# Tail of the feed-forward down-projection: the last two output tiles finished on the vector engine from a reloaded partial sum, with the final slot computed in two column halves

A Trainium2 kernel in raw Bass, reviewed for correctness before it was run.

## The reference

~~~python
import jax, jax.numpy as jnp
from jax import lax
import numpy as np
D_MODEL = 2048
BATCH = 1
SEQ = 512
DEPTH = 1
SB_HEADS = 8
SB_HEAD_DIM = 128
SB_WIDTH = SB_HEADS * SB_HEAD_DIM
SB_BLOCK = 128
HG_HEADS = 8
HG_KEY_DIM = 128
HG_VAL_DIM = 128
HG_K_WIDTH = HG_HEADS * HG_KEY_DIM
HG_V_WIDTH = HG_HEADS * HG_VAL_DIM
HG_CHUNK = 64
IN_COLS = 3 * SB_WIDTH + 2 * HG_K_WIDTH + 2 * HG_V_WIDTH + 2 * D_MODEL
D_FF = 5632
CONV_WIDTH = 3
EPS = 1e-6
kernel_name = "hybrid_stickbreaking_hgrn2_convffn"
def rmsnorm(x, g):
    xf = x.astype(jnp.float32)
    y = xf * lax.rsqrt(jnp.mean(xf * xf, axis=-1, keepdims=True) + EPS)
    return (y * g.astype(jnp.float32)).astype(x.dtype)
def split_heads(a, n_heads):
    b, s, w = a.shape
    return a.reshape(b, s, n_heads, w // n_heads).transpose(0, 2, 1, 3)
def merge_heads(a):
    b, h, s, d = a.shape
    return a.transpose(0, 2, 1, 3).reshape(b, s, h * d)
def stick_breaking_attention(q, k, v):
    seq = q.shape[2]
    scale = SB_HEAD_DIM ** -0.5
    outs = []
    for blk in range(seq // SB_BLOCK):
        t0, t1 = blk * SB_BLOCK, (blk + 1) * SB_BLOCK
        qb = q[:, :, t0:t1].astype(jnp.float32)
        kb = k[:, :, :t1].astype(jnp.float32)
        z = jnp.einsum('bhtd,bhsd->bhts', qb, kb) * scale
        t_idx = t0 + jnp.arange(SB_BLOCK)[:, None]
        s_idx = jnp.arange(t1)[None, :]
        strict = s_idx < t_idx
        log_keep = jnp.where(strict, jax.nn.log_sigmoid(-z), 0.0)
        later = lax.cumsum(log_keep, axis=3, reverse=True) - log_keep
        log_w = jnp.where(strict, jax.nn.log_sigmoid(z) + later, -jnp.inf)
        w = jnp.exp(log_w)
        outs.append(jnp.einsum('bhts,bhsd->bhtd', w, v[:, :, :t1].astype(jnp.float32)))
    return jnp.concatenate(outs, axis=2).astype(v.dtype)
def hgrn2_chunkwise(q, k, v, log_f):
    b_, h_, seq, dk = q.shape
    dv = v.shape[-1]
    n_chunks = seq // HG_CHUNK
    def to_chunks(a):
        return jnp.moveaxis(a.astype(jnp.float32).reshape(b_, h_, n_chunks, HG_CHUNK, a.shape[-1]), 2, 0)
    qc, kc, vc, gc = to_chunks(q), to_chunks(k), to_chunks(v), to_chunks(log_f)
    causal = jnp.tril(jnp.ones((HG_CHUNK, HG_CHUNK), dtype=bool))[:, :, None]
    def step(state, inp):
        qi, ki, vi, gi = inp
        b = jnp.cumsum(gi, axis=2)
        o_inter = jnp.einsum('bhtd,bhde->bhte', qi * jnp.exp(b), state)
        diff = b[:, :, :, None, :] - b[:, :, None, :, :]
        decay = jnp.exp(jnp.where(causal, diff, -jnp.inf))
        scores = jnp.einsum('bhtd,bhsd,bhtsd->bhts', qi, ki, decay)
        o_intra = jnp.einsum('bhts,bhse->bhte', scores, vi)
        b_last = b[:, :, -1:, :]
        k_dec = ki * jnp.exp(b_last - b)
        new_state = jnp.exp(b_last[:, :, 0, :])[..., None] * state + jnp.einsum('bhsd,bhse->bhde', k_dec, vi)
        return new_state, o_inter + o_intra
    state0 = jnp.zeros((b_, h_, dk, dv), jnp.float32)
    _, o = lax.scan(step, state0, (qc, kc, vc, gc))
    return jnp.moveaxis(o, 0, 2).reshape(b_, h_, seq, dv)
def causal_depthwise_conv(a, w, bias):
    seq = a.shape[1]
    a_pad = jnp.pad(a, ((0, 0), (CONV_WIDTH - 1, 0), (0, 0)))
    out = bias
    for j in range(CONV_WIDTH):
        out = out + w[j] * a_pad[:, j:j + seq]
    return out
def setup_inputs(seed: int = 0) -> dict:
    key = jax.random.key(seed)
    ks = jax.random.split(key, 16)
    f32 = jnp.float32
    nrm = lambda k, shape, s: jax.random.normal(k, shape, f32) * s
    return {
        "x": nrm(ks[0], (BATCH, SEQ, D_MODEL), 1.0),
        "g_mix": 1.0 + nrm(ks[1], (DEPTH, D_MODEL), 0.02),
        "w_in": nrm(ks[2], (DEPTH, D_MODEL, IN_COLS), D_MODEL ** -0.5),
        "g_q": 1.0 + nrm(ks[3], (DEPTH, SB_HEAD_DIM), 0.02),
        "g_k": 1.0 + nrm(ks[4], (DEPTH, SB_HEAD_DIM), 0.02),
        "lb_logits": nrm(ks[5], (DEPTH + 1, HG_K_WIDTH), 0.5),
        "g_hg_out": 1.0 + nrm(ks[6], (DEPTH, HG_VAL_DIM), 0.02),
        "p_a": nrm(ks[7], (DEPTH, SB_WIDTH, D_MODEL), SB_WIDTH ** -0.5),
        "p_b": nrm(ks[8], (DEPTH, HG_V_WIDTH, D_MODEL), HG_V_WIDTH ** -0.5),
        "w_o": nrm(ks[9], (DEPTH, D_MODEL, D_MODEL), D_MODEL ** -0.5),
        "g_ffn": 1.0 + nrm(ks[10], (DEPTH, D_MODEL), 0.02),
        "w_up": nrm(ks[11], (DEPTH, D_MODEL, 2 * D_FF), D_MODEL ** -0.5),
        "conv_w": nrm(ks[12], (DEPTH, CONV_WIDTH, 2 * D_FF), CONV_WIDTH ** -0.5),
        "conv_b": nrm(ks[13], (DEPTH, 2 * D_FF), 0.02),
        "w_down": nrm(ks[14], (DEPTH, D_FF, D_MODEL), D_FF ** -0.5),
    }
def reference(x, g_mix, w_in, g_q, g_k, lb_logits, g_hg_out, p_a, p_b, w_o,
              g_ffn, w_up, conv_w, conv_b, w_down):
    splits = [SB_WIDTH, 2 * SB_WIDTH, 3 * SB_WIDTH,
              3 * SB_WIDTH + HG_K_WIDTH, 3 * SB_WIDTH + 2 * HG_K_WIDTH,
              3 * SB_WIDTH + 2 * HG_K_WIDTH + HG_V_WIDTH,
              3 * SB_WIDTH + 2 * HG_K_WIDTH + 2 * HG_V_WIDTH,
              3 * SB_WIDTH + 2 * HG_K_WIDTH + 2 * HG_V_WIDTH + D_MODEL]
    lower_bounds = jnp.cumsum(jax.nn.softmax(lb_logits.astype(jnp.float32), axis=0), axis=0)
    h = x
    for layer in range(DEPTH):
        u = rmsnorm(h, g_mix[layer])
        proj = u @ w_in[layer]
        sb_q, sb_k, sb_v, hg_q, hg_f, hg_i, hg_og, gate_a, gate_b = jnp.split(proj, splits, axis=-1)
        q = rmsnorm(split_heads(sb_q, SB_HEADS), g_q[layer])
        k = rmsnorm(split_heads(sb_k, SB_HEADS), g_k[layer])
        v = split_heads(sb_v, SB_HEADS)
        y_a = merge_heads(stick_breaking_attention(q, k, v))
        lb = lower_bounds[layer].reshape(1, HG_HEADS, 1, HG_KEY_DIM)
        f = lb + (1.0 - lb) * jax.nn.sigmoid(split_heads(hg_f, HG_HEADS).astype(jnp.float32))
        o_b = hgrn2_chunkwise(jax.nn.silu(split_heads(hg_q, HG_HEADS)), 1.0 - f,
                              split_heads(hg_i, HG_HEADS), jnp.log(f))
        o_b = rmsnorm(o_b, g_hg_out[layer])
        y_b = (merge_heads(o_b) * jax.nn.silu(hg_og.astype(jnp.float32))).astype(h.dtype)
        m = jax.nn.sigmoid(gate_a) * (y_a @ p_a[layer]) + jax.nn.sigmoid(gate_b) * (y_b @ p_b[layer])
        h = h + m @ w_o[layer]
        up = rmsnorm(h, g_ffn[layer]) @ w_up[layer]
        up = causal_depthwise_conv(up, conv_w[layer], conv_b[layer])
        gate, val = jnp.split(up, 2, axis=-1)
        h = h + (jax.nn.silu(gate) * val) @ w_down[layer]
    return h
_drawn_inputs = setup_inputs
def setup_inputs(seed=0):
    import zlib
    import numpy as np
    out = dict(_drawn_inputs(seed))
    spreads = {}
    factors = {'g_mix': 4.102,
     'g_q': 28.393,
     'g_k': 26.674,
     'lb_logits': 2.908,
     'g_hg_out': 8.0,
     'g_ffn': 13.263,
     'conv_b': 13.085}
    for name, (base, spread) in spreads.items():
        noise = np.random.default_rng([zlib.crc32(name.encode()), seed]).standard_normal(out[name].shape)
        drawn = base * np.exp(spread * noise) if base else spread * noise
        out[name] = __import__('jax').numpy.asarray(drawn.astype(out[name].dtype))
    for name, factor in factors.items():
        out[name] = (out[name] * factor).astype(out[name].dtype)
    return out
~~~

## The kernel before

This version passed the check below.

Parts that the change does not touch are left out, as marked.

~~~python
import numpy as np
import concourse.bass as bass
from concourse import mybir
F32 = mybir.dt.float32
F32R = mybir.dt.float32r
I32 = mybir.dt.int32
ALU = mybir.AluOpType
ACT = mybir.ActivationFunctionType
P = 128
SEQ = 512
DM = 2048
KT = DM // P
HEADS = 8
FF = 5632
FT = FF // P
EPS = 1e-6
SCALE = float(P) ** -0.5
MASKED = -(2.0 ** 100)
UK = 8
UC = UK * P
WSLOTS = 4
LEAD = 2
NB = SEQ // P
LEVELS = 7
HEAD_UNITS = 22
HEAD_TILES = 11
HEADS_PER_BODY = 2
BODY1 = HEADS_PER_BODY * HEAD_UNITS
UNITS1 = HEADS * HEAD_UNITS
UNITS2 = 2 * KT
UNITS3 = 2 * KT
GROUP = 4
START2 = UNITS1
START3 = START2 + UNITS2
START4 = START3 + UNITS3
HALF = SEQ // 2
KP = KT // 2
CYCLE = KP + GROUP
RING = 6
SC = 4 * P
WC = 7 * P
GROUPS_F = [[0, 1]] + [list(range(4 * g + 2, 4 * g + 6)) for g in range(10)] + [[FT - 2, FT - 1]]
STAGES, END_STAGES, END = 2, 8, 168
def feed_forward_slots():
    def whole(c, g):
        nonlocal d
        d += 1
        return (c, d - 1, GROUPS_F[g], True, True)
    slots, d = [], 0
    for f in range(FT):
        slots += [("up", f, kp) for kp in range(KP)]
        if 2 <= f < 6:
            slots += [("down", [whole(c, 0), whole(c + 1, 0)]) for c in range(4 * (f - 2), 4 * (f - 1), 2)]
        elif f >= 6:
            slots += [("down", [whole(c, (f - 2) // 4)]) for c in range((f - 2) % 4 * 4, (f - 2) % 4 * 4 + 4)]
    def pair(c):
        nonlocal d
        d += 2
        return [("down", [(c, d - 2, GROUPS_F[10], True, False)]),
                ("down", [(c, d - 2, GROUPS_F[11], False, True), (c + 1, d - 1, GROUPS_F[11], True, False)]),
                ("down", [(c + 1, d - 1, GROUPS_F[10], False, True)])]
    slots += pair(8)
    slots += [("down", [whole(c, 11), whole(c + 1, 11)]) for c in range(0, 8, 2)]
    return slots + pair(10) + pair(12) + pair(14)
TABLE = feed_forward_slots()
SLOTS = len(TABLE)
LOOP0, BODY, LOOPS = 56, 96, 4
LOOP_END = LOOP0 + LOOPS * BODY
UPS = [sum(t[0] == "up" for t in TABLE[:n]) for n in range(SLOTS + 1)]
START_F = [TABLE.index(("up", f, 0)) for f in range(FT)]
assert SLOTS == 528 and TABLE[LOOP0] == ("up", 6, 0) and TABLE[LOOP_END] == ("up", 38, 0)
DOWNS = sorted((d, c) for t in TABLE if t[0] == "down" for c, d, _, _, last in t[1] if last)
assert END == min(part[1] for t in TABLE[START_F[-1] + CYCLE:] for part in t[1])
assert [d for d, c in DOWNS] == list(range((len(GROUPS_F) - 1) * KT + 8))
S4, A12, A22, A11, S1, S3, S2 = range(7)
B21, B22, B11, T1, T3, T2, T4 = range(7)
PRODUCTS = [(A11, B11, 0, 0), (S2, T2, 0, 1), (A12, B21, 1, 0), (S4, B22, 1, 1),
# ... lines 78 to 81 left out
ROW = [0, 512, 896, 1152, 1280]
P_MIX, P_FFN, P_CONV = 0, KT, 2 * KT
P_LB0 = P_CONV + 2 * FT * 4
P_LB1 = P_LB0 + HEADS
P_GQ = P_LB1 + HEADS
P_GK, P_GH = P_GQ + 1, P_GQ + 2
NPAR = P_GQ + 3
EXP_LN_SET, SIGMOID_SET = 6, 2
# ... lines 90 to 98 left out
def build_program(nc, x_t, wstream, wslots, params, out_t):
    gates_dram = nc.dram_tensor("gates_scratch", (KT, 2, P, SEQ), F32, kind="Internal").ap()
    base = (nc.sbuf_base + 63) // 64 * 64
    T = SEQ * 4
# ... lines 103 to 121 left out
    NZ = ROW[4]
# ... lines 123 to 128 left out
    S = sb("S", NB * SEQ, at)
# ... lines 130 to 153 left out
    K = 1024
    ring_at = [0, 7 * K, 14 * K, 21 * K, R1 + 46 * K, R1 + 53 * K]
    w4_raw = [sb(f"w4_raw{j}", WC, a) for j, a in enumerate(ring_at)]
    w4_lo = [sb(f"w4_lo{j}", WC, a, F32R) for j, a in enumerate(ring_at)]
    w4_hi = [sb(f"w4_hi{j}", WC, a + 4 * WC, F32R) for j, a in enumerate(ring_at)]
    VC = 7 * HALF
    kp_at = [R2 + 8 * VC * j for j in range(4)] + [32 * K, R1, R1 + 32 * K, R1 + 14 * K]
    v_hi = [sb(f"v_hi{j}", VC, a, F32R) for j, a in enumerate(kp_at)]
    v_lo = [sb(f"v_lo{j}", VC, a + 4 * VC, F32R) for j, a in enumerate(kp_at)]
    assert 32 * K + 8 * VC + T <= R1 and kp_at[3] + 8 * VC + 4 * T <= R4 and R1 + 64 * K == R2
    vr_at = [R4 - 4 * T, R4 - 2 * T, tile[2]]
    v_raw = [sb(f"v_raw{j}", 2 * SEQ, a) for j, a in enumerate(vr_at)]
    t_raw = sb("t_raw", 4 * HALF, c0)
    assert c0 + 2 * T <= c1
    s_at = [R1 + 28 * K, R1 + 60 * K, R4 - 4 * T, R4 - 2 * T] + [R4 + 2 * T * j for j in range(4)]
    s_hi = [sb(f"s_hi{j}", SEQ, a, F32R) for j, a in enumerate(s_at)]
    s_raw = [sb(f"s_raw{j}", SEQ, a + T) for j, a in enumerate(s_at)]
    s_lo = [sb(f"s_lo{j}", SEQ, a + T, F32R) for j, a in enumerate(s_at)]
    PAD = 2
    a_pad = [sb("a_gate", SEQ + PAD, tile[8]), sb("a_val", SEQ + PAD, tile[8] + T + 32)]
    y_gate, y_val = sb("y_gate", SEQ, tile[10] + 64), sb("y_val", SEQ, tile[11] + 64)
    stage = [sb(f"stage{j}", SEQ, c0 + 64 + T * j) for j in range(STAGES)]
    assert c0 + 64 + STAGES * T <= c1
    stage_end = [sb(f"stage_end{j}", SEQ, R2 + T * j) for j in range(END_STAGES)]
    u_sum, v_sum, g_sum = sb("u_sum", HALF, 28 * K), sb("v_sum", HALF, 29 * K), sb("g_sum", SEQ, 30 * K)
    r_tok4 = sb("r_tok4", SEQ, 46 * K)
    c0 = c1
    ones = sb("ones", P, c0)
    c0 += 4 * P
    par = sb("par", NPAR, c0)
    c0 = (c0 + 4 * NPAR + 31) // 32 * 32
    lb = sb("lb", 4 * HEADS, c0)
    c0 += 16 * HEADS
    gq_s = sb("gq_s", 1, c0)
    wait_cell = sb("wait_cell", 1, c0 + 32)
    first_cell = sb("first_cell", 1, c0 + 64)
    c0 += 96
    assert base + c0 <= nc.sbuf_usable_end
    ntri, nones, nmask = (sb(n, P, tile[j]) for j, n in enumerate(("ntri", "nones", "nmask")))
    bank = [nc.alloc_psum_tensor(f"bank{j}", [P, SEQ], F32) for j in range(8)]
    Z = bank[2:6]
    misc_a, misc_b = bank[6], bank[7]
    BANKS2, BANKS3 = [2, 3, 4, 5], [6, 7]
    sem = nc.alloc_semaphore
# ... lines 198 to 220 left out
    gate_in = [sem(f"gate_in{j}") for j in range(2)]
    gate_sig, m_raw_ready, m_hi_ready, m_ready = (
        sem("gate_sig"), sem("m_raw_ready"), sem("m_hi_ready"), sem("m_ready"))
    xr_in = [sem(f"xr_in{j}") for j in range(2)]
    h_stored = [sem(f"h_stored{j}") for j in range(2)]
    h_sq_ready, v_raw_ready, t_step, t_ready, v_hi_ready, v_ready = (
        sem("h_sq_ready"), sem("v_raw_ready"), sem("t_step"), sem("t_ready"), sem("v_hi_ready"), sem("v_ready"))
    w4_in = [sem(f"w4_in{j}") for j in range(RING)]
    w4_step, w4_sums, w4_hi_ready, w4_ready, slot_done = (
        sem("w4_step"), sem("w4_sums"), sem("w4_hi_ready"), sem("w4_ready"), sem("slot_done"))
    p1_ready, up_out, first_out, a_ready, dve4_step = (
        sem("p1_ready"), sem("up_out"), sem("first_out"), sem("a_ready"), sem("dve4_step"))
    pad_ready, conv_start, conv_ready, silu_ready = (
        sem("pad_ready"), sem("conv_start"), sem("conv_ready"), sem("silu_ready"))
    s_raw_ready, s_hi_ready, s_ready = sem("s_raw_ready"), sem("s_hi_ready"), sem("s_ready")
    down_out = sem("down_out")
    added = [sem(f"added{j}") for j in range(STAGES + END_STAGES)]
    stage_free = sem("stage_free")
    act_step, dve_step = sem("act_step"), sem("dve_step")
    def cols(t, j, n=SEQ):
        return t[:, bass.ds(j * n, n)] if not isinstance(j, int) else t[:, j * n:(j + 1) * n]
    def col(t, j):
        return t[:, bass.ds(j, 1)] if not isinstance(j, int) else t[:, j:j + 1]
    def place(n):
        if isinstance(n, int):
            return n, n % RING, n // RING + 1
        i, c = n
        at_ = LOOP0 + c
        return i * BODY + at_, at_ % RING, i * (BODY // RING) + (at_ // RING + 1)
    def entry(n):
        return TABLE[n] if isinstance(n, int) else TABLE[LOOP0 + n[1]]
    def later(n, k):
        return n + k if isinstance(n, int) else (n[0], n[1] + k)
    def is_up(n):
        return entry(n)[0] == "up"
    def exists(n):
        return not isinstance(n, int) or n < SLOTS
    def ups_before(n):
        return UPS[n] if isinstance(n, int) else n[0] * (UPS[LOOP0 + BODY] - UPS[LOOP0]) + UPS[LOOP0 + n[1]]
    def group_of(n, f):
        return f if isinstance(n, int) else n[0] * 8 + f
    def stage_of(d):
        if d < END:
            return stage[d % STAGES], added[d % STAGES], 16 * (d // STAGES + 1)
        j = (d - END) % END_STAGES
        return stage_end[j], added[STAGES + j], 16 * ((d - END) // END_STAGES + 1)
    def down_of(n, d):
        return d if isinstance(n, int) else n[0] * 32 + d
# ... lines 269 to 276 left out
    LEVEL_AT = {0: (0, 0), 1: (0, 256), 2: (1, 0), 3: (1, 256), 4: (0, 0), 5: (0, 256), 6: (1, 0)}
    ROUND = [(0, 1, 2, 3), (4, 5, 6)]
    with nc.Block() as block:
        @block.sync
        def _(sp_):
            def load_unit(n, slot):
                sp_.dma_start(w_raw[slot][:, :], wstream[n, :, :]
                              if isinstance(n, int) else wstream[bass.ds(n, 1), :, :]
                              .rearrange("o p c -> (o p) c")).then_inc(w_in_slot[slot], 16)
            def load_slot(n, ring):
                sp_.dma_start(w4_raw[ring][:, 0:SC], wslots[n, :, :]
                              if isinstance(n, int) else wslots[bass.ds(n, 1), :, :]
                              .rearrange("o p c -> (o p) c")).then_inc(w4_in[ring], 16)
            XC = KT * SEQ // 8
            sp_.dma_start(par[:, :], params).then_inc(par_in, 16)
            load_unit(0, 0)
            for e in range(8):
                sp_.dma_start(x_in[:, e * XC:(e + 1) * XC], x_t[:, e * XC:(e + 1) * XC]).then_inc(x_arrived[e], 16)
                if e == 2:
                    load_unit(1, 1)
            load_unit(2, 2)
            load_unit(3, 3)
            with sp_.Fori(1, START4 // WSLOTS) as r:
                for slot in range(WSLOTS):
                    sp_.wait_ge(unit_done, r * WSLOTS + (slot + 1))
                    load_unit(r * WSLOTS + slot, slot)
            for n in range(RING):
                sp_.wait_ge(unit_done, WSLOTS + START4 - WSLOTS + min(n, WSLOTS - 1) + 1)
                load_slot(n, n)
            with sp_.Fori(0, SLOTS // RING - 1) as r:
                for ring in range(RING):
                    sp_.wait_ge(slot_done, r * RING + (ring + 1))
                    load_slot(r * RING + (RING + ring), ring)
        @block.gpsimd
        def _(pool):
            n = 0
            def step(ins):
                nonlocal n
                ins.then_inc(const_step, 1)
                n += 1
                pool.wait_ge(const_step, n)
            step(pool.memset(ones[:, :], 1.0))
            step(pool.memset(nones[:, :], -1.0))
            step(pool.memset(nmask[:, :], MASKED))
            step(pool.affine_select(out=ident[:, :], in_=ones[:, :], compare_op=ALU.is_equal, fill=0.0,
                                    base=0, pattern=[[-1, P]], channel_multiplier=1))
            step(pool.affine_select(out=ntri[:, :], in_=nones[:, :], compare_op=ALU.is_ge, fill=0.0,
                                    base=0, pattern=[[-1, P]], channel_multiplier=1))
            step(pool.affine_select(out=nmask[:, :], in_=nmask[:, :], compare_op=ALU.is_ge, fill=0.0,
                                    base=0, pattern=[[-1, P]], channel_multiplier=1))
            for L in range(LEVELS):
                m, g = 1 << L, 64 >> L
# ... lines 329 to 352 left out
                    pool.wait_ge(m_raw_ready, r * 2 + (j - 1))
                    load_gates(r * 2 + j, j)
            for j in range(2):
                pool.wait_ge(m_raw_ready, KT)
                pool.dma_start(xr[j][:, :], x_t[:, j * SEQ:(j + 1) * SEQ]).then_inc(xr_in[j], 16)
            with pool.Fori(0, KT // 2 - 1) as r:
                for j in range(2):
                    pool.wait_ge(tile_out, r * 2 + (2 + TILES3 + j + 1))
                    pool.dma_start(cols(out_t, r * 2 + j), hb[j][:, :]).then_inc(h_stored[j], 16)
                    pool.dma_start(xr[j][:, :], cols(x_t, r * 2 + (j + 2))).then_inc(xr_in[j], 16)
            for j in range(2):
                c = KT - 2 + j
                pool.wait_ge(tile_out, 2 + TILES3 + c + 1)
                pool.dma_start(cols(out_t, c), hb[j][:, :]).then_inc(h_stored[j], 16)
            for j in range(2):
                pool.wait_ge(h_stored[j], 16 * KT // 2)
            pool.sem_inc(stage_free, STAGES)
            seen = 0
            for d, c in DOWNS:
                buf, done, _ = stage_of(d)
                pool.wait_ge(down_out, GROUP + d + 1)
                pool.dma_start(out_t[:, c * SEQ:(c + 1) * SEQ], buf[:, :], accum_op=ALU.add).then_inc(done, 16)
                while seen < (d if d < END else d - END_STAGES + 2):
                    _, done, value = stage_of(seen)
                    pool.wait_ge(done, value)
                    pool.sem_inc(stage_free, 1)
                    seen += 1
            for d in range(seen, len(DOWNS)):
                _, done, value = stage_of(d)
                pool.wait_ge(done, value)
        @block.scalar
        def _(act):
            steps = Steps(act, act_step)
            def split_hi(n, slot, arrived):
                act.wait_ge(w_in_slot[slot], arrived)
                act.wait_ge(unit_done, n + 1)
                act.activation(w_hi[slot][:, :], w_raw[slot][:, :], ACT.Copy).then_inc(w_hi_ready, 1)
            def split_ahead(start, i, body, p):
                q = p + LEAD
                if isinstance(i, int):
                    n = start + i * body + q
                    if WSLOTS <= n < START4:
                        split_hi(n, n % WSLOTS, 16 * (n // WSLOTS + 1))
                else:
                    assert start % WSLOTS == 0 and body % WSLOTS == 0
                    split_hi(i * body + (start + q), q % WSLOTS,
# ... lines 399 to 401 left out
            XC = KT * SEQ // 4
# ... lines 403 to 421 left out
            def load_tables(table_set):
                act.add_instruction(mybir.InstLoadActFuncSet(name=nc.get_next_instruction_name(),
                                                             act_func_set_id=table_set, engine=act.engine))
            def inv_sqrt_start(ready, value, done):
                act.wait_ge(ready, value)
                steps.did(act.activation(rs[:, :], ms[:, :], ACT.Ln))
                steps.wait()
                act.activation(rs[:, :], rs[:, :], ACT.Exp, scale=-0.5).then_inc(done, 1)
            def squares_of(x, hi):
                steps.did(act.activation(sq[:, :], x, ACT.Square))
# ... lines 432 to 515 left out
            YC = GROUP * SEQ
# ... lines 517 to 544 left out
            def hi_kp(i):
                act.wait_ge(t_ready, i + 1)
                act.activation(v_hi[i][:, 0:3 * HALF], v_raw[i % 3][:, 0:3 * HALF], ACT.Copy)
                act.activation(v_hi[i][:, 3 * HALF:VC], t_raw[:, :], ACT.Copy).then_inc(v_hi_ready, 1)
            def hi_slot(n):
                if exists(n):
# ... lines 551 to 553 left out
                    else:
                        act.wait_ge(w4_in[ring], loads * 16)
                    width = WC if is_up(n) else SC
                    act.activation(w4_hi[ring][:, 0:width], w4_raw[ring][:, 0:width], ACT.Copy).then_inc(w4_hi_ready, 1)
            for i in range(KP - 1):
                for p in range(4):
# ... lines 560 to 573 left out
            def p1_copy(n, f):
                act.wait_ge(slot_done, place(n)[0] - n_since(n, f))
                if f > 1:
                    act.wait_ge(first_out, 1)
# ... lines 578 to 580 left out
                b0 = 4 * (f == 1)
                act.activation(g_sum[:, 0:HALF], bank[b0][:, 0:HALF], ACT.Copy).then_inc(p1_ready, 1)
            def n_since(n, f):
                return (n if isinstance(n, int) else LOOP0 + n[1]) - (START_F[f] + KP)
# ... lines 585 to 595 left out
            def s_high(n, f):
                act.wait_ge(s_raw_ready, group_of(n, f + 1))
                act.activation(s_hi[f % 8][:, :], s_raw[f % 8][:, :], ACT.Copy).then_inc(s_hi_ready, 1)
            def take_down(n, d, slots_done):
                act.wait_ge(slot_done, slots_done)
                if d < END:
                    act.wait_ge(stage_free, down_of(n, d + 1))
                elif d >= END + END_STAGES:
                    act.wait_ge(stage_free, STAGES + d - END_STAGES + 1)
                act.activation(stage_of(d)[0][:, :], bank[GROUP + d % GROUP][:, :], ACT.Copy).then_inc(down_out, 1)
            act.sem_inc(down_out, GROUP)
            def position(n):
# ... lines 608 to 641 left out
                if 2 <= f < 6:
                    if q == KP:
                        p1_copy(n, f)
                    if q == KP + 1:
                        conv_term(n, f, 0)
                        conv_term(n, f, 1)
                        take_down(n, d0, slots_done)
                        take_down(n, d0 + 1, slots_done)
                if 6 <= f < FT - 1:
                    if q == KP:
                        p1_copy(n, f)
                    if q == KP + 1:
                        take_down(n, d0, slots_done)
                    if q == KP + 2:
                        conv_term(n, f, 0)
                        take_down(n, d0 + 1, slots_done)
                    if q == KP + 3:
                        conv_term(n, f, 1)
                if f == FT - 1:
                    if q == KP:
                        p1_copy(n, f)
                        conv_term(n, f, 0)
                        conv_term(n, f, 1)
                        silu(n, f)
                    if q == KP + 2:
                        s_high(n, f)
                    if KP < q <= CYCLE:
                        take_down(n, d0 + q - KP - 1, slots_done)
                    if q > CYCLE:
                        for c, d, _, _, last in TABLE[n - 1][1]:
                            if last:
                                take_down(n, d, slots_done)
            for n in range(LOOP0):
                position(n)
            with act.Fori(0, LOOPS) as i:
                for c in range(BODY):
                    position((i, c))
            for n in range(LOOP_END, SLOTS):
                position(n)
            take_down(SLOTS, len(DOWNS) - 1, SLOTS)
        @block.vector
        def _(dve):
            steps = Steps(dve, dve_step)
            def split_lo(n, slot):
                dve.wait_ge(w_hi_ready, n + 1)
                dve.tensor_tensor(w_lo[slot][:, :], w_raw[slot][:, :], w_hi[slot][:, :].bitcast(F32),
                                  ALU.subtract).then_inc(w_ready, 1)
            def split_ahead(start, i, body, p):
                q = p + LEAD
                if isinstance(i, int):
                    n = start + i * body + q
                    if WSLOTS < n < START4:
                        split_lo(n, n % WSLOTS)
                else:
                    split_lo(i * body + (start + q), q % WSLOTS)
            dve.sem_inc(tile_out, 2)
            dve.wait_ge(par_in, 16)
            steps.did(dve.tensor_scalar(gq_s[:, :], col(par, P_GQ), SCALE, None, ALU.mult))
            steps.did(dve.tensor_tensor(lb[:, 0:HEADS], par[:, P_LB0:P_LB0 + HEADS],
                                        par[:, P_LB1:P_LB1 + HEADS], ALU.max))
            steps.wait()
            for j, at_ in enumerate((P_LB0, P_LB1)):
                dve.tensor_tensor(lb[:, (2 + j) * HEADS:(3 + j) * HEADS], par[:, at_:at_ + HEADS],
                                  lb[:, 0:HEADS], ALU.subtract).then_inc(lb_max, 1)
            XC = KT * SEQ // 4
# ... lines 707 to 732 left out
            steps.wait()
            dve.tensor_tensor(sq[:, :], x_sq[:, 0:SEQ], x_sq[:, SEQ:2 * SEQ], ALU.add).then_inc(sumsq_ready, 1)
            dve.wait_ge(lb_exp, 1)
            steps.did(dve.tensor_tensor(lb[:, 2 * HEADS:3 * HEADS], lb[:, 0:HEADS], lb[:, HEADS:2 * HEADS], ALU.add))
# ... lines 737 to 742 left out
            STEPS0 = steps.n
            def mean_square(psum, width, done):
                dve.tensor_scalar(ms[:, :], psum[:, :], 1.0 / width, EPS, ALU.mult, ALU.add).then_inc(done, 1)
            def newton(st, out):
                st.did(dve.tensor_tensor(tmp[:, :], rs[:, :], rs[:, :], ALU.mult))
# ... lines 748 to 761 left out
            def level(L):
                m = 1 << L
                X = halves(xl[:, L * SEQ:(L + 1) * SEQ], m)
                F_, G_ = halves(pre, m), halves(suf, m)
                Q, K = halves(qn, m), halves(kn, m)
# ... lines 767 to 803 left out
            def phase1_body(i):
                for hh in range(HEADS_PER_BODY):
                    def per(a, b):
                        return i * (HEADS_PER_BODY * a) + (hh * a + b)
                    def take(t, out):
                        dve.wait_ge(unit_done, per(HEAD_UNITS, WSLOTS + 2 * t + 2))
                        b = t if late and t < 4 else (hh * HEAD_TILES + t) % 2
                        dve.tensor_tensor(out, bank[b][:, :], r_tok[:, :], ALU.mult).then_inc(tile_out, 1)
                    def normed(k, x, gain):
                        dve.wait_ge(rs_ready, per(3, k))
# ... lines 814 to 941 left out
            YC = GROUP * SEQ
# ... lines 943 to 950 left out
            with dve.Fori(0, KT // 2) as i:
                for c in range(2):
                    for p in range(2):
# ... lines 954 to 960 left out
                        if p == 1:
                            mr = cols(m_raw, i * 2 + c)
                            dve.wait_ge(tile_out, i * 4 + (2 + TILES2 + 2 * c + 2))
                            dve.tensor_tensor(mr, tmp[:, :], og[:, :], ALU.add).then_inc(m_raw_ready, 1)
                            dve.wait_ge(m_hi_ready, i * 2 + (c + 1))
                            dve.wait_ge(m_raw_ready, i * 2 + (c + 1))
# ... lines 967 to 971 left out
            def tile3(c):
# ... lines 973 to 975 left out
                if i > 0:
                    dve.wait_ge(h_stored[j], 16 * i)
                dve.wait_ge(unit_done, WSLOTS + done)
                dve.tensor_tensor(hb[j][:, :], bank[BANKS3[j]][:, :], xr[j][:, :], ALU.add).then_inc(tile_out, 1)
                dve.wait_ge(h_sq_ready, c + 1)
                steps.wait()
# ... lines 982 to 1003 left out
            def sums(n):
# ... lines 1005 to 1008 left out
                w = w4_raw[ring]
                dve.wait_ge(w4_in[ring], loads * 16)
                dve.tensor_tensor(blocks(w, S1, 2).rearrange("p (a c) -> p a c", a=2),
                                  blocks(w, 0).unsqueeze(1).broadcast_to((P, 2, P)),
                                  blocks(w, A22, 2).rearrange("p (a c) -> p a c", a=2),
                                  ALU.add).then_inc(w4_step, 1)
                dve.wait_ge(w4_step, u * 2 + 1)
                dve.tensor_tensor(blocks(w, S2), blocks(w, S1), blocks(w, A11), ALU.add).then_inc(w4_step, 1)
                dve.wait_ge(w4_step, u * 2 + 2)
                dve.tensor_tensor(blocks(w, S4), blocks(w, A12), blocks(w, S2), ALU.add).then_inc(w4_sums, 1)
            def lo_slot(n):
                if exists(n):
# ... lines 1021 to 1023 left out
                    dve.tensor_tensor(w4_lo[ring][:, 0:width], w4_raw[ring][:, 0:width],
                                      w4_hi[ring][:, 0:width].bitcast(F32), ALU.subtract).then_inc(w4_ready, 1)
            for i in range(KP - 1):
                for p in range(4):
# ... lines 1028 to 1056 left out
            def take_up(n, f):
# ... lines 1058 to 1060 left out
                dve.tensor_tensor(a_pad[1][:, PAD:PAD + SEQ].rearrange("p (a c) -> p a c", a=2),
                                  v_sum[:, :].unsqueeze(1).broadcast_to((P, 2, HALF)),
                                  bank[b0 + 2][:, :].rearrange("p (a c) -> p a c", a=2), ALU.add).then_inc(dve4_step, 1)
                dve.wait_ge(dve4_step, fn * DVE_STEPS4 + 3)
                dve.tensor_tensor(a_pad[0][:, PAD:PAD + SEQ], bank[b0 + 1][:, :], g_sum[:, :],
                                  ALU.add).then_inc(first_out if f == 1 else up_out, 1)
            def normalise(n, f):
                fn = group_of(n, f)
                if f == 1:
                    dve.wait_ge(first_out, 1)
                else:
                    dve.wait_ge(up_out, group_of(n, max(f, 1)))
                dve.tensor_tensor(a_pad[0][:, PAD:PAD + SEQ], a_pad[0][:, PAD:PAD + SEQ], r_tok4[:, :],
                                  ALU.mult).then_inc(a_ready, 1)
# ... lines 1075 to 1170 left out
                        combine(n, f)
                        take_up(n, f)
                        normalise(n, f)
                        conv_tap(n, f, 0, 1)
                        conv_tap(n, f, 0, 0)
                    if q == KP + 1:
                        conv_tap(n, f, 1, 1)
                        conv_tap(n, f, 1, 0)
                        product(n, f)
                    if q == KP + 3:
                        s_low(n, f)
            for n in range(LOOP0):
                position(n)
            with dve.Fori(0, LOOPS) as i:
                for c in range(BODY):
                    position((i, c))
            for n in range(LOOP_END, SLOTS):
                position(n)
        @block.tensor
        def _(pe):
            pe.sem_inc(unit_done, WSLOTS)
            def three(out, slot, kk, hi, lo, first, last):
                wh = w_hi[slot][:, kk * P:(kk + 1) * P]
                wl = w_lo[slot][:, kk * P:(kk + 1) * P]
                nc.tensor.matmul(out, wh, hi, start=first, stop=False)
                nc.tensor.matmul(out, wh, lo, start=False, stop=False)
                return nc.tensor.matmul(out, wl, hi, start=False, stop=last)
            def unit(n, slot, b, hi, lo, k0, first, last, ready=None, step=None, halfway=None):
                pe.wait_ge(w_ready, n + 1)
                for kk in range(UK):
                    if ready is not None and kk % step == 0:
                        pe.wait_ge(ready, (k0 + kk) // step + 1)
                    ins = three(bank[b][:, :], slot, kk, cols(hi, k0 + kk), cols(lo, k0 + kk),
                                first and kk == 0, last and kk == UK - 1)
                    if halfway is not None and kk == UK // 2 - 1:
                        halfway()
                ins.then_inc(unit_done, 1)
            def sum_squares(out, x):
                return nc.tensor.matmul(out[:, :], ones[:, :], x, start=True, stop=True)
            def sum_split_squares(hi):
                nc.tensor.matmul(misc_a[:, :], ones_r[:, :], hi[:, :], start=True, stop=False)
                return nc.tensor.matmul(misc_a[:, :], ones_r[:, :], sq_lo[:, :], start=False, stop=True)
            def to_tokens():
                for b in range(NB):
                    ins = nc.tensor.transpose(misc_b[:, b * P:(b + 1) * P], v_in[:, b * P:(b + 1) * P], ident[:, :])
                ins.then_inc(vt_done, 1)
            def mix(out):
                for b in range(NB):
                    ins = nc.tensor.matmul(out[:, b * P:SEQ], v_tok[:, b * P:(b + 1) * P],
                                           S[:, b * SEQ + b * P:(b + 1) * SEQ], start=b == 0, stop=b == NB - 1,
                                           skip_group_check=True)
# ... lines 1222 to 1303 left out
            with pe.Fori(0, KT // 2) as i:
                for c in range(2):
                    for br in range(2):
                        p = 2 * c + br
                        pe.wait_ge(tile_out, i * 4 + (TILES2 + p - 1))
                        unit(i * 4 + (START2 + p), p, BANKS2[p], y_hi, y_lo, UK * br, True, True, y_ready, GROUP)
            def unit3(i, p, c, half):
                if half == 0:
                    pe.wait_ge(tile_out, i * 2 + (TILES3 + c + 1))
                pe.wait_ge(m_ready, UK * (half + 1))
                unit(i * 4 + (START3 + p), p, BANKS3[c], m_hi, m_lo, UK * half, half == 0, half == 1)
            with pe.Fori(0, KP - 1) as i:
# ... lines 1316 to 1319 left out
            def up_slot(n):
# ... lines 1321 to 1326 left out
                if f > 1 and kp == 0:
                    pe.wait_ge(up_out, group_of(n, f - 1))
                pe.wait_ge(w4_ready, at_ + 1)
                for w, x, b, half in PRODUCTS:
                    out = bank[4 * (f == 1) + b][:, half * HALF:(half + 1) * HALF]
                    wh, wl = (t[ring][:, w * P:(w + 1) * P] for t in (w4_hi, w4_lo))
                    xh, xl_ = (t[kp][:, x * HALF:(x + 1) * HALF] for t in (v_hi, v_lo))
                    nc.tensor.matmul(out, wh, xh, start=kp == 0 and half == 0, stop=False, skip_group_check=True)
                    nc.tensor.matmul(out, wh, xl_, start=False, stop=False, skip_group_check=True)
                    ins = nc.tensor.matmul(out, wl, xh, start=False, stop=kp == KP - 1, skip_group_check=True)
                ins.then_inc(slot_done, 1)
            def down_slot(n):
                at_, ring, loads = place(n)
                kk = 0
                pe.wait_ge(first_out, 1)
                pe.wait_ge(w4_ready, at_ + 1)
                for c, d, fs, first, last in entry(n)[1]:
                    pe.wait_ge(s_ready, group_of(n, fs[-1] + 1))
                    pe.wait_ge(down_out, down_of(n, d + 1))
                    out = bank[GROUP + d % GROUP][:, :]
                    for f in fs:
                        wh, wl = (t[ring][:, kk * P:(kk + 1) * P] for t in (w4_hi, w4_lo))
                        sh, sl = s_hi[f % 8][:, :], s_lo[f % 8][:, :]
                        nc.tensor.matmul(out, wh, sh, start=first and f == fs[0], stop=False)
                        nc.tensor.matmul(out, wh, sl, start=False, stop=False)
                        ins = nc.tensor.matmul(out, wl, sh, start=False, stop=last and f == fs[-1])
                        kk += 1
                ins.then_inc(slot_done, 1)
            def slot4(n):
                if is_up(n):
                    up_slot(n)
                else:
                    down_slot(n)
                if isinstance(n, int) and n == 3:
                    pe.wait_ge(tile_out, 2 + TILES3 + KT)
                    pe.wait_ge(sumsq_ready, 2)
                    sum_squares(bank[7], tmp[:, :]).then_inc(rms_sum, 1)
            for n in range(LOOP0):
                slot4(n)
            with pe.Fori(0, LOOPS) as i:
                for c in range(BODY):
                    slot4((i, c))
            for n in range(LOOP_END, SLOTS):
                slot4(n)
def column_tiles(w):
    k, n = w.shape
    return w.reshape(k // UC, UK, P, n // P, P).transpose(3, 0, 2, 1, 4).reshape(n // P, k // UC, P, UC)
def weight_stream(w_in, p_a, p_b, w_o):
    s = np.empty((START4, P, UC), np.float32)
    wi = column_tiles(w_in)
    H = HEADS
    for h in range(H):
        order = [h, H + h, 2 * H + h, 4 * H + h, 3 * H + h, 5 * H + h, 6 * H + h,
                 7 * H + 2 * h, 7 * H + 2 * h + 1, 7 * H + KT + 2 * h, 7 * H + KT + 2 * h + 1]
        for t, c in enumerate(order):
            s[h * HEAD_UNITS + 2 * t:h * HEAD_UNITS + 2 * t + 2] = wi[c]
    s[START2:START3:2] = column_tiles(p_a)[:, 0]
    s[START2 + 1:START3:2] = column_tiles(p_b)[:, 0]
    s[START3:START4] = column_tiles(w_o).reshape(UNITS3, P, UC)
    s[START4 - 3], s[START4 - 2] = s[START4 - 2].copy(), s[START4 - 3].copy()
    return s
def slot_stream(w_up, w_down):
    s = np.empty((SLOTS, P, SC), np.float32)
    up = w_up.reshape(KP, 2, P, 2, FT, P).transpose(4, 0, 2, 3, 1, 5)
    a11, a12, a21, a22 = up[..., 0, 0, :], up[..., 0, 1, :], up[..., 1, 0, :], up[..., 1, 1, :]
    up = np.concatenate([a21, a12, a22, a11], axis=-1)
    down = w_down.reshape(FT, P, KT, P).transpose(1, 0, 2, 3)
    for n, slot in enumerate(TABLE):
        if slot[0] == "up":
            s[n] = up[slot[1], slot[2]]
# ... lines 1397 to 1401 left out
def kernel(x, g_mix, w_in, g_q, g_k, lb_logits, g_hg_out, p_a, p_b, w_o, g_ffn, w_up, conv_w, conv_b, w_down):
# ... lines 1403 to 1418 left out
    args = [nc.dram_tensor(n, a.shape, F32, kind="ExternalInput").ap() for n, a in arrays.items()]
    out = nc.dram_tensor("out_t", (P, KT * SEQ), F32, kind="ExternalOutput").ap()
# ... lines 1421 to 1424 left out
~~~

## The change

The change shortens the end of the kernel by taking the last two output tiles off the path of copy, accumulating DMA and DMA wait. The sync engine reloads the partial sums of those two tiles from `out_t` early, while matmuls still run. The vector engine then adds the PSUM result to them, and plain DMAs store the sums. The last slot is computed in two halves of 256 columns, so that adding and storing the first half overlaps with the matmuls of the second.

~~~diff
--- before.py
+++ after.py
@@ -40,8 +40,9 @@
 SC = 4 * P
 WC = 7 * P
 GROUPS_F = [[0, 1]] + [list(range(4 * g + 2, 4 * g + 6)) for g in range(10)] + [[FT - 2, FT - 1]]
 STAGES, END_STAGES, END = 2, 8, 168
+LAST = 2
 def feed_forward_slots():
     def whole(c, g):
         nonlocal d
         d += 1
@@ -174,8 +175,10 @@
     y_gate, y_val = sb("y_gate", SEQ, tile[10] + 64), sb("y_val", SEQ, tile[11] + 64)
     stage = [sb(f"stage{j}", SEQ, c0 + 64 + T * j) for j in range(STAGES)]
     assert c0 + 64 + STAGES * T <= c1
     stage_end = [sb(f"stage_end{j}", SEQ, R2 + T * j) for j in range(END_STAGES)]
+    part_sum = sb("part_sum", LAST * SEQ, R2 + T * END_STAGES)
+    last_out = sb("last_out", LAST * SEQ, R2 + T * (END_STAGES + LAST))
     u_sum, v_sum, g_sum = sb("u_sum", HALF, 28 * K), sb("v_sum", HALF, 29 * K), sb("g_sum", SEQ, 30 * K)
     r_tok4 = sb("r_tok4", SEQ, 46 * K)
     c0 = c1
     ones = sb("ones", P, c0)
@@ -235,8 +238,10 @@
     s_raw_ready, s_hi_ready, s_ready = sem("s_raw_ready"), sem("s_hi_ready"), sem("s_ready")
     down_out = sem("down_out")
     added = [sem(f"added{j}") for j in range(STAGES + END_STAGES)]
     stage_free = sem("stage_free")
+    part_sum_in, half_done, last_ready, last_stored = (
+        sem("part_sum_in"), sem("half_done"), sem("last_ready"), sem("last_stored"))
     act_step, dve_step = sem("act_step"), sem("dve_step")
     def cols(t, j, n=SEQ):
         return t[:, bass.ds(j * n, n)] if not isinstance(j, int) else t[:, j * n:(j + 1) * n]
     def col(t, j):
@@ -306,8 +311,23 @@
             with sp_.Fori(0, SLOTS // RING - 1) as r:
                 for ring in range(RING):
                     sp_.wait_ge(slot_done, r * RING + (ring + 1))
                     load_slot(r * RING + (RING + ring), ring)
+            _, c = DOWNS[-LAST]
+            d = max(d for d, c_ in DOWNS[:-LAST] if c_ >= c)
+            for e in range(d + 1 - STAGES, d + 1):
+                _, done, value = stage_of(e)
+                sp_.wait_ge(done, value)
+            sp_.wait_ge(slot_done, SLOTS - RING)
+            sp_.dma_start(part_sum[:, :], out_t[:, c * SEQ:]).then_inc(part_sum_in, 16)
+            sp_.wait_ge(last_ready, 1)
+            sp_.dma_start(out_t[:, c * SEQ:(c + 1) * SEQ], last_out[:, 0:SEQ]).then_inc(last_stored, 16)
+            for half in range(2):
+                at_ = SEQ + HALF * half
+                sp_.wait_ge(last_ready, 2 + half)
+                sp_.dma_start(out_t[:, c * SEQ + at_:c * SEQ + at_ + HALF],
+                              last_out[:, at_:at_ + HALF]).then_inc(last_stored, 16)
+            sp_.wait_ge(last_stored, 16 * 3)
         @block.gpsimd
         def _(pool):
             n = 0
             def step(ins):
@@ -367,18 +387,18 @@
             for j in range(2):
                 pool.wait_ge(h_stored[j], 16 * KT // 2)
             pool.sem_inc(stage_free, STAGES)
             seen = 0
-            for d, c in DOWNS:
+            for d, c in DOWNS[:-LAST]:
                 buf, done, _ = stage_of(d)
                 pool.wait_ge(down_out, GROUP + d + 1)
                 pool.dma_start(out_t[:, c * SEQ:(c + 1) * SEQ], buf[:, :], accum_op=ALU.add).then_inc(done, 16)
                 while seen < (d if d < END else d - END_STAGES + 2):
                     _, done, value = stage_of(seen)
                     pool.wait_ge(done, value)
                     pool.sem_inc(stage_free, 1)
                     seen += 1
-            for d in range(seen, len(DOWNS)):
+            for d in range(seen, len(DOWNS) - LAST):
                 _, done, value = stage_of(d)
                 pool.wait_ge(done, value)
         @block.scalar
         def _(act):
@@ -668,18 +688,17 @@
                     if KP < q <= CYCLE:
                         take_down(n, d0 + q - KP - 1, slots_done)
                     if q > CYCLE:
                         for c, d, _, _, last in TABLE[n - 1][1]:
-                            if last:
+                            if last and d < len(DOWNS) - LAST:
                                 take_down(n, d, slots_done)
             for n in range(LOOP0):
                 position(n)
             with act.Fori(0, LOOPS) as i:
                 for c in range(BODY):
                     position((i, c))
             for n in range(LOOP_END, SLOTS):
                 position(n)
-            take_down(SLOTS, len(DOWNS) - 1, SLOTS)
         @block.vector
         def _(dve):
             steps = Steps(dve, dve_step)
             def split_lo(n, slot):
@@ -1185,8 +1204,21 @@
                 for c in range(BODY):
                     position((i, c))
             for n in range(LOOP_END, SLOTS):
                 position(n)
+            dve.wait_ge(part_sum_in, 16)
+            dve.wait_ge(slot_done, SLOTS - 1)
+            dve.tensor_tensor(last_out[:, 0:SEQ], bank[GROUP + DOWNS[-2][0] % GROUP][:, :], part_sum[:, 0:SEQ],
+                              ALU.add).then_inc(last_ready, 1)
+            for half in range(2):
+                at_ = HALF * half
+                if half == 0:
+                    dve.wait_ge(half_done, 1)
+                else:
+                    dve.wait_ge(slot_done, SLOTS)
+                dve.tensor_tensor(last_out[:, SEQ + at_:SEQ + at_ + HALF],
+                                  bank[GROUP + DOWNS[-1][0] % GROUP][:, at_:at_ + HALF],
+                                  part_sum[:, SEQ + at_:SEQ + at_ + HALF], ALU.add).then_inc(last_ready, 1)
         @block.tensor
         def _(pe):
             pe.sem_inc(unit_done, WSLOTS)
             def three(out, slot, kk, hi, lo, first, last):
@@ -1348,9 +1380,9 @@
                         wh, wl = (t[ring][:, kk * P:(kk + 1) * P] for t in (w4_hi, w4_lo))
                         sh, sl = s_hi[f % 8][:, :], s_lo[f % 8][:, :]
                         nc.tensor.matmul(out, wh, sh, start=first and f == fs[0], stop=False)
                         nc.tensor.matmul(out, wh, sl, start=False, stop=False)
-                        ins = nc.tensor.matmul(out, wl, sh, start=False, stop=last and f == fs[-1])
+                        ins = nc.tensor.matmul(out, wl, sh, start=False, stop=(last or d == DOWNS[-1][0]) and f == fs[-1])
                         kk += 1
                 ins.then_inc(slot_done, 1)
             def slot4(n):
                 if is_up(n):
@@ -1365,10 +1397,23 @@
                 slot4(n)
             with pe.Fori(0, LOOPS) as i:
                 for c in range(BODY):
                     slot4((i, c))
-            for n in range(LOOP_END, SLOTS):
+            for n in range(LOOP_END, SLOTS - 1):
                 slot4(n)
+            at_, ring, loads = place(SLOTS - 1)
+            pe.wait_ge(w4_ready, SLOTS)
+            _, d, fs, _, _ = entry(SLOTS - 1)[1][0]
+            for half in range(2):
+                here = slice(HALF * half, HALF * (half + 1))
+                out = bank[GROUP + d % GROUP][:, here]
+                for kk, f in enumerate(fs):
+                    wh, wl = (t[ring][:, kk * P:(kk + 1) * P] for t in (w4_hi, w4_lo))
+                    sh, sl = s_hi[f % 8][:, here], s_lo[f % 8][:, here]
+                    nc.tensor.matmul(out, wh, sh, start=False, stop=False, skip_group_check=True)
+                    nc.tensor.matmul(out, wh, sl, start=False, stop=False, skip_group_check=True)
+                    ins = nc.tensor.matmul(out, wl, sh, start=False, stop=f == fs[-1], skip_group_check=True)
+                ins.then_inc((half_done, slot_done)[half], 1)
 def column_tiles(w):
     k, n = w.shape
     return w.reshape(k // UC, UK, P, n // P, P).transpose(3, 0, 2, 1, 4).reshape(n // P, k // UC, P, UC)
 def weight_stream(w_in, p_a, p_b, w_o):
~~~

## The check

The check is the build for the chip, then a run in the instruction-level simulator with its race detector on. The run must end, and the outputs must be finite and agree with the reference within bounds. The ways it can end:

A. it passes
B. a data race: two accesses to the same memory (SBUF, PSUM or DRAM) that nothing orders, a PSUM bank conflict among them
C. a semaphore race: a wait that different increments can meet, or an increment or clear that is not ordered with a wait and can change what the wait sees
D. deadlock or hang: instructions wait on each other for ever, whether the build finds the cycle, the simulator stops, or the run times out
E. NaN or inf turns up in an output or on the way
F. wrong values: finite, but they differ from the reference by more than the check allows
G. a read of memory that was never written or still holds another tile's data, or an access out of bounds
H. the build refuses the kernel: no space, an operand or instruction that the hardware rules do not allow, or a check of the builder such as low-precision accumulation
I. the chip stops the program with an error

## The review, before the run

**Table numbers.** `DOWNS` has 184 entries. The last two are (182, 14) and (183, 15), in banks 4 + 182 % 4 = 6 and 4 + 183 % 4 = 7. Slot 525 starts d = 182. Slot 526 ends it and starts d = 183 with f = 42, 43. Slot 527 adds f = 38..41.

**Reload of `part_sum`.**
- The latest earlier write to tiles 14 and 15 is d = 159, so SP waits for d = 158 and 159: `added[0]` and `added[1]` at 16·80 = 1280.
- For d < `END` Pool waits for d − 1 before it issues d + 1, so two DMAs on `added[0]` or on `added[1]` are never in flight together. The earlier accumulations and the `h_stored` writes are ordered too.
- Later accumulations go to tiles 0..13. Safe.

**SBUF reuse.**
- `part_sum` is R2+16K..20K and `last_out` is R2+20K..24K. `stage_end` ends at R2+16K.
- Both new buffers lie over `v_hi[1]` and `v_lo[1]` (R2+14K..28K), last read in slot 501. SP waits `slot_done` ≥ 522 and DVE ≥ 527. Safe.

**Counts.**
- ACT now takes d = 0..181, so `down_out` ends at 4 + 182 = 186, and pool's last wait is 4 + 181 + 1 = 186.
- Slot 526 needs 184, which is given once d = 179 is taken.
- `stage_free` must reach 176 for d = 181. Pool gives 2 + 174 after it issues d = 180.
- `slot_done` reaches 527 after slot 526 and 528 after the second half.
- `last_ready` goes 1, 2, 3 from one engine. `last_stored` is waited on only at its full 48.
- No wait cycle: the DVE tail comes after all `position` calls, so `w4_ready` still reaches 528.

**Numerics and written bits.** The first matmul of d = 183 has `start=True` over all 512 columns of bank 7. The half-width matmuls with `start=False` therefore accumulate in both halves. `part_sum` holds h plus groups 0..9, and PSUM holds groups 10 and 11, so the total is right. The early `stop` and `skip_group_check=True` deal with the group check.

**Bank 6.** DVE reads it after `dve.wait_ge(slot_done, SLOTS - 1)`. By then PE writes only bank 7. Safe.

**Bank 7, the least trustworthy place.**
- Both halves use `out = bank[GROUP + d % GROUP][:, here]`, that is columns 0..255 and then 256..511 of the same 2 KiB bank, on all 128 partitions.
- After the first half PE raises `half_done` and goes straight on to the 12 matmuls of the second half, with no wait.
- On `dve.wait_ge(half_done, 1)` DVE reads `bank[GROUP + DOWNS[-1][0] % GROUP][:, at_:at_ + HALF]` with `at_ = 0`, which is bank 7.
- `half_done` orders the read after the first-half writes only. Nothing orders it against the second-half writes. The next order point, `slot_done` ≥ 528, comes after that read in DVE's program.
- The overlap is the purpose of the split, and twelve 256-column matmuls are easily long enough for it to happen.

The bytes are disjoint, but the Trainium skill's PSUM page says that two engines collide on bank × 32-partition quadrant even at disjoint columns. A TensorE write against a VectorE read raises an error there and can return wrong data. Elsewhere in the visible code, readers wait until PE has left the bank (`take_down` and `down_out` rotate over banks 4..7). A race detector that knows banks should report this pair. Putting the second half in another bank, with its own f = 42, 43 part, would remove the conflict.

The remaining doubt is whether the detector compares bytes or banks. By bytes, the version would pass.

Chances: A 0.15, B 0.76, C 0.02, D 0.01, E 0.01, F 0.02, G 0.01, H 0.02, I 0.00.

Forecast: B

## The result

The version failed with a data race.

~~~text
PsumBankConflict: PSUM bank conflict (core 0): DVE READ(bank7) and the earlier PE WRITE(bank7) both use PSUM bank 7, partitions 0-31, and nothing orders them: the earlier instruction is PE instruction #15958 and engine DVE is only synchronized with PE instructions through #15946. Two engines may not access one 2048-byte PSUM bank within the same 32-partition quadrant at the same time, reads included and whether or not their bytes overlap (here partitions 0-127 on PE and 0-127 on DVE): the bank is one single-ported RAM per partition and the hardware does not arbitrate. On trn2 the NEFF runs to completion and NRT reports TRAINIUM_NC_ERROR_TYPE_PSUM_COLLISION (NRT_EXEC_COMPLETED_WITH_ERR, code 1004), a colliding read can return corrupted data and a colliding Activation or DVE write is mostly dropped; measured for every pairing of a PE write, an Activation read or write and a DVE read or write in one block, clean across quadrants and across banks. Order the two with a semaphore wait, or put them on different banks. (neuron-cc's scheduler fences such pairs, in a pass concourse does not run; Tile serializes the accesses to each PSUM bank.)
Prior Instruction I-17060 :  PE Matmult out=[dt.float32@bank7_set+256:[[512, 128], [1, 256]]] in=[dt.float32r@s_hi1_148_set+256:[[512, 128], [1, 256]], dt.float32r@w4_lo5_120_set+384:[[896, 128], [1, 128]]] start_tensor_calc=False stop_tensor_calc=True tile_size=(128, 128) tile_position=(0, 0)  update:S[slot_done]++1
Current Instruction I-8692 : DVE TensorTensor wait:S[half_done]>=1 out=[dt.float32@last_out_186_set+512:[[1024, 128], [1, 256]]] in=[dt.float32@bank7_set:[[512, 128], [1, 256]], dt.float32@part_sum_185_set+512:[[1024, 128], [1, 256]]] op=AluOpType.add  update:S[last_ready]++1
~~~

## The repair

A later version passed the same check. Against the failing version:

~~~diff
--- before.py
+++ after.py
@@ -1210,19 +1210,19 @@
             dve.tensor_tensor(last_out[:, 0:SEQ], bank[GROUP + DOWNS[-2][0] % GROUP][:, :], part_sum[:, 0:SEQ],
                               ALU.add).then_inc(last_ready, 1)
             for half in range(2):
                 at_ = HALF * half
                 if half == 0:
                     dve.wait_ge(half_done, 1)
                 else:
                     dve.wait_ge(slot_done, SLOTS)
                 dve.tensor_tensor(last_out[:, SEQ + at_:SEQ + at_ + HALF],
-                                  bank[GROUP + DOWNS[-1][0] % GROUP][:, at_:at_ + HALF],
+                                  bank[half][:, 0:HALF],
                                   part_sum[:, SEQ + at_:SEQ + at_ + HALF], ALU.add).then_inc(last_ready, 1)
         @block.tensor
         def _(pe):
             pe.sem_inc(unit_done, WSLOTS)
             def three(out, slot, kk, hi, lo, first, last):
                 wh = w_hi[slot][:, kk * P:(kk + 1) * P]
                 wl = w_lo[slot][:, kk * P:(kk + 1) * P]
                 nc.tensor.matmul(out, wh, hi, start=first, stop=False)
                 nc.tensor.matmul(out, wh, lo, start=False, stop=False)
@@ -1361,64 +1361,67 @@
                 pe.wait_ge(w4_ready, at_ + 1)
                 for w, x, b, half in PRODUCTS:
                     out = bank[4 * (f == 1) + b][:, half * HALF:(half + 1) * HALF]
                     wh, wl = (t[ring][:, w * P:(w + 1) * P] for t in (w4_hi, w4_lo))
                     xh, xl_ = (t[kp][:, x * HALF:(x + 1) * HALF] for t in (v_hi, v_lo))
                     nc.tensor.matmul(out, wh, xh, start=kp == 0 and half == 0, stop=False, skip_group_check=True)
                     nc.tensor.matmul(out, wh, xl_, start=False, stop=False, skip_group_check=True)
                     ins = nc.tensor.matmul(out, wl, xh, start=False, stop=kp == KP - 1, skip_group_check=True)
                 ins.then_inc(slot_done, 1)
+            def in_halves(ring, at_, fs, first):
+                for half in range(2):
+                    here = slice(HALF * half, HALF * (half + 1))
+                    out = bank[half][:, 0:HALF]
+                    for kk, f in enumerate(fs, at_):
+                        wh, wl = (t[ring][:, kk * P:(kk + 1) * P] for t in (w4_hi, w4_lo))
+                        sh, sl = s_hi[f % 8][:, here], s_lo[f % 8][:, here]
+                        nc.tensor.matmul(out, wh, sh, start=first and f == fs[0], stop=False)
+                        nc.tensor.matmul(out, wh, sl, start=False, stop=False)
+                        ins = nc.tensor.matmul(out, wl, sh, start=False, stop=not first and f == fs[-1])
+                    if half == 0 and not first:
+                        ins.then_inc(half_done, 1)
+                return ins
             def down_slot(n):
                 at_, ring, loads = place(n)
                 kk = 0
                 pe.wait_ge(first_out, 1)
                 pe.wait_ge(w4_ready, at_ + 1)
                 for c, d, fs, first, last in entry(n)[1]:
                     pe.wait_ge(s_ready, group_of(n, fs[-1] + 1))
                     pe.wait_ge(down_out, down_of(n, d + 1))
+                    if d == DOWNS[-1][0]:
+                        ins = in_halves(ring, kk, fs, first)
+                        continue
                     out = bank[GROUP + d % GROUP][:, :]
                     for f in fs:
                         wh, wl = (t[ring][:, kk * P:(kk + 1) * P] for t in (w4_hi, w4_lo))
                         sh, sl = s_hi[f % 8][:, :], s_lo[f % 8][:, :]
                         nc.tensor.matmul(out, wh, sh, start=first and f == fs[0], stop=False)
                         nc.tensor.matmul(out, wh, sl, start=False, stop=False)
-                        ins = nc.tensor.matmul(out, wl, sh, start=False, stop=(last or d == DOWNS[-1][0]) and f == fs[-1])
+                        ins = nc.tensor.matmul(out, wl, sh, start=False, stop=last and f == fs[-1])
                         kk += 1
                 ins.then_inc(slot_done, 1)
             def slot4(n):
                 if is_up(n):
                     up_slot(n)
                 else:
                     down_slot(n)
                 if isinstance(n, int) and n == 3:
                     pe.wait_ge(tile_out, 2 + TILES3 + KT)
                     pe.wait_ge(sumsq_ready, 2)
                     sum_squares(bank[7], tmp[:, :]).then_inc(rms_sum, 1)
             for n in range(LOOP0):
                 slot4(n)
             with pe.Fori(0, LOOPS) as i:
                 for c in range(BODY):
                     slot4((i, c))
-            for n in range(LOOP_END, SLOTS - 1):
+            for n in range(LOOP_END, SLOTS):
                 slot4(n)
-            at_, ring, loads = place(SLOTS - 1)
-            pe.wait_ge(w4_ready, SLOTS)
-            _, d, fs, _, _ = entry(SLOTS - 1)[1][0]
-            for half in range(2):
-                here = slice(HALF * half, HALF * (half + 1))
-                out = bank[GROUP + d % GROUP][:, here]
-                for kk, f in enumerate(fs):
-                    wh, wl = (t[ring][:, kk * P:(kk + 1) * P] for t in (w4_hi, w4_lo))
-                    sh, sl = s_hi[f % 8][:, here], s_lo[f % 8][:, here]
-                    nc.tensor.matmul(out, wh, sh, start=False, stop=False, skip_group_check=True)
-                    nc.tensor.matmul(out, wh, sl, start=False, stop=False, skip_group_check=True)
-                    ins = nc.tensor.matmul(out, wl, sh, start=False, stop=f == fs[-1], skip_group_check=True)
-                ins.then_inc((half_done, slot_done)[half], 1)
 def column_tiles(w):
     k, n = w.shape
     return w.reshape(k // UC, UK, P, n // P, P).transpose(3, 0, 2, 1, 4).reshape(n // P, k // UC, P, UC)
 def weight_stream(w_in, p_a, p_b, w_o):
     s = np.empty((START4, P, UC), np.float32)
     wi = column_tiles(w_in)
     H = HEADS
     for h in range(H):
         order = [h, H + h, 2 * H + h, 4 * H + h, 3 * H + h, 5 * H + h, 6 * H + h,
~~~

## Which parts matter

Each of these was run through the same check:

- only the part of the repair at lines 1219 to 1219 (from `bank[GROUP + DOWNS[-1][0] % GROUP][:, at_:at_ + HALF],`) of the failing version: gave wrong values ("output 0 (1, 512, 2048): relative error 2.935e-01 (under 2e-2 is asked for); farthest at (0, 132, 1946): -790.5360107421875 for -54.34369659423828")
- only the part of the repair at lines 1370 to 1370 (from `def down_slot(n):`) of the failing version: failed with a data race, as before
- the repair without its part at lines 1219 to 1219 (from `bank[GROUP + DOWNS[-1][0] % GROUP][:, at_:at_ + HALF],`) of the failing version: gave wrong values ("output 0 (1, 512, 2048): relative error 1.267e-01 (under 2e-2 is asked for); farthest at (0, 211, 2018): 411.47564697265625 for 89.31949615478516")
- the repair without its part at lines 1378 to 1378 (from `out = bank[GROUP + d % GROUP][:, :]`) of the failing version: deadlocked ("DeadlockException: Deadlock detected! / simulate(): machine quiescent with 7 timeline(s) still parked — deadlock: /   core 0 I-17055: parked on DeviceAcquire { device: Engine { engine: DVE, component: WAIT_STAGE }, role: OTHER, parts: DeviceParts { mask: 65535, mode: 0 } }")
- the repair without its part at lines 1384 to 1384 (from `ins = nc.tensor.matmul(out, wl, sh, start=False, stop=(last or d == DO`) of the failing version: passed the check

## Why

**The fault.** The new PE tail computes the last slot in two halves inside one PSUM bank. The lines are `out = bank[GROUP + d % GROUP][:, here]` on PE and `bank[GROUP + DOWNS[-1][0] % GROUP][:, at_:at_ + HALF]` on DVE. With d = 183 both name bank 4 + 183 % 4 = 7, on all 128 partitions.

**Order of events.** The slot has four `f` values (38 to 41) and three matmuls for each, so each half is 12 matmuls. The last matmul of the first half raises `half_done`. PE then issues the 12 matmuls of the second half with no wait between. DVE passes `dve.wait_ge(half_done, 1)` and reads columns 0 to 255 of bank 7. Nothing in either program orders that read against the second-half writes to columns 256 to 511. The next wait, `dve.wait_ge(slot_done, SLOTS)`, stands after the read.

**The message agrees.**
- The PE write has `bank7_set+256`, `w4_lo5` at offset 384 (kk = 3) and `s_hi1` (41 % 8 = 1), and it updates `slot_done`. It is the last matmul of the second half.
- It is PE #15958, and DVE is synchronized only through #15946. The gap is 12, one half, so #15946 fits the matmul that raises `half_done`.
- The DVE instruction waits for `half_done` ≥ 1 and reads `bank7_set` from column 0.

The columns are disjoint. The rule that is broken goes by bank and quadrant.

**The repair.** `in_halves` gives each half its own bank, `out = bank[half][:, 0:HALF]`, and DVE reads `bank[half][:, 0:HALF]`. While DVE reads bank 0 after `half_done`, PE writes only bank 1. Bank 1 is read after `slot_done` reaches 528. The whole accumulation of d = 183 moves, f = 42 and 43 of slot 526 included. Banks 0 and 1 were last used by the up products. Slot 526 waits `s_ready` for f = 43, which comes after the reads of those products. This cures the conflict and keeps the overlap.

**What the runs of parts decide.**
- With only the DVE operand changed, no race is reported but the values are wrong. PE still accumulates in bank 7 while DVE adds what banks 0 and 1 held. The farthest element, column 1946, lies in tile 15.
- The full repair without the DVE operand also gives wrong values. DVE then reads bank 7, which d = 183 no longer writes. By the table it last held d = 179.
- Only the definition of `in_halves` leaves the race as before, since nothing calls it.
- Without the branch that calls `in_halves`, the run deadlocks. The printed instruction is parked on DVE's wait stage; by the code, DVE's tail is stuck at `dve.wait_ge(half_done, 1)`, after its `position` calls. The only remaining increment of `half_done` is inside `in_halves`, which nothing then calls. The printed text does not name the semaphore, so this link is read from the code.
- The change back to `stop=last and f == fs[-1]` is not needed. Without it the repair passes, because for d = 183 `continue` skips that line.

For this repair, the branch on PE and the DVE operand are thus both needed. The removal of the hand-written tail and the change of `SLOTS - 1` to `SLOTS` are not shown singly.

A smaller fix, making DVE wait for `slot_done` ≥ `SLOTS` before both halves, would order the pair but lose the overlap. Not run.

**Not settled.** The detector reports missing order. It does not show how long the read and the writes overlap in time.

## On a chip

Yes, wherever the read and a second-half matmul overlap in time. The PSUM page of the Trainium skill records that a TensorE write against a VectorE read in one bank and quadrant, disjoint columns included, raises the collision error (status 1004) and mostly returns wrong data to the reader. No chip run of this kernel is shown.

## The review in hindsight

The review was right in letter and in place. The deciding step was to ask what `half_done` orders: "`half_done` orders the read after the first-half writes only." It also named the 12 unguarded matmuls that follow, the same distance that the tool reports between #15946 and #15958.

It worked out bank 7 from 4 + 183 % 4 instead of stopping at the disjoint column slices, and it applied the bank and quadrant rule. Its one stated doubt, whether the detector compares bytes or banks, was settled by the message: "whether or not their bytes overlap".

The cure it proposed, another bank for the second half with its own f = 42, 43 part, is close to the repair that passed, which moves both halves to banks 0 and 1. The other areas that it called safe (the `part_sum` reload, the SBUF overlay, the semaphore counts) drew no complaint in the repaired run, which keeps those lines except PE's increments for the last slot. No real flaw shows.

## What to carry to other kernels

When a change splits one PSUM tile so that an engine drains the first part while PE fills the rest, compute the bank number of both parts. Disjoint columns of one bank still conflict on the same quadrant, so check that each part has its own bank, or that a wait orders the read against every write to the shared bank. A semaphore on the first part's last matmul orders nothing against the matmuls that come after it. When an accumulation moves to another bank, move every matmul of the group and the reader together, since the runs with only one side moved gave wrong values.
